# A change to a kernel

A Trainium2 kernel in raw Bass for eight cores. Each change is traced through the code before it is run; then its result is given, and at the end why.

## The inputs

From the reference program:

~~~python
D_MODEL = 1024
BATCH = 1
SEQ = 1024
DEPTH = 1
N_HEADS = 16
HEAD_DIM = 64
MIX_WIDTH = N_HEADS * HEAD_DIM
N_MIXERS = 2
SB_Q_BLOCK = 128
MOBA_BLOCK = 256
MOBA_TOPK = 3
MOBA_Q_CHUNK = 32
REL_BUCKETS = 32
REL_MAX_DIST = 128
LN_EPS = 1e-5
DEEPNORM_ALPHA = (2.0 * DEPTH) ** 0.25
DEEPNORM_BETA = (8.0 * DEPTH) ** -0.25
NEG_INF = -1e30
kernel_name = "hybrid_stickbreak_moba_deepnorm"
_drawn_inputs = setup_inputs
def setup_inputs(seed: int = 0) -> dict:
    key = jax.random.key(seed)
    kx, kin, kout, kg, kb, kr = jax.random.split(key, 6)
    x = jax.random.normal(kx, (BATCH, SEQ, D_MODEL), jnp.float32)
    w_in = jax.random.normal(kin, (DEPTH, D_MODEL, 4 * MIX_WIDTH), jnp.float32) * D_MODEL ** -0.5
    w_out = (jax.random.normal(kout, (DEPTH, MIX_WIDTH, D_MODEL), jnp.float32)
             * MIX_WIDTH ** -0.5 * DEEPNORM_BETA)
    ln_g = 1.0 + 0.02 * jax.random.normal(kg, (DEPTH, D_MODEL), jnp.float32)
    ln_b = 0.02 * jax.random.normal(kb, (DEPTH, D_MODEL), jnp.float32)
    rel_table = 0.2 * jax.random.normal(kr, (REL_BUCKETS, N_HEADS), jnp.float32)
    return {"x": x, "w_in": w_in, "w_out": w_out, "ln_g": ln_g, "ln_b": ln_b,
            "rel_table": rel_table}
def setup_inputs(seed=0):
    import zlib
    import numpy as np
    out = dict(_drawn_inputs(seed))
    spreads = {}
    factors = {}
    for name, (base, spread) in spreads.items():
        noise = np.random.default_rng([zlib.crc32(name.encode()), seed]).standard_normal(out[name].shape)
        drawn = base * np.exp(spread * noise) if base else spread * noise
        out[name] = __import__('jax').numpy.asarray(drawn.astype(out[name].dtype))
    for name, factor in factors.items():
        out[name] = (out[name] * factor).astype(out[name].dtype)
    return out
~~~

## The kernel

This version passes the check below. Parts that the changes do not touch are left out, as marked.

~~~python
from contextlib import ExitStack
import concourse.bass as bass
from concourse import mybir
F32 = mybir.dt.float32
F32R = mybir.dt.float32r
BF16 = mybir.dt.bfloat16
ALU = mybir.AluOpType
ACT = mybir.ActivationFunctionType
CORES = 8
P = 128
SEQ = 1024
DM = 1024
HEAD = 64
PAIRS = DM // (2 * HEAD)
KT = DM // P
ROWS = SEQ // CORES
LATE = ROWS // 2
HALF = SEQ // 2
QH = HALF // P
# ... lines 20 to 29 stand in the diff
PIECE_STARTS = (0, 2, 4)
PIECES = tuple(slice(a * P, b * P) for a, b in zip(PIECE_STARTS, (*PIECE_STARTS[1:], KT)))
PIECE_AFTER = {1: 1, 3: 2}
FIRST_ORDER = ((0, 0), (1, 0), (0, 1), (1, 1), (0, 2), (1, 2), (0, 3), (1, 3), (0, 4), (0, 5), (1, 4), (0, 6), (1, 5),
               (0, 7), (1, 6), (1, 7))
HALVES = (0, 1)
SAME_WEIGHTS = (0, 2, 1)
PROJ = (0, 1)
# ... lines 38 to 115 stand in the diff
        k_lo = sb("k_lo", [P, HALF], F32R)
        k_both = sb("k_both", [P, 2, HALF], F32R)
        q_diag = sb("q_diag", [P, 2, P], F32R)
# ... lines 119 to 126 stand in the diff
        wt1 = sb("wt1", [P, QH, 4, P], F32R)
        osum = sb("osum", [P, 2, ROWS])
        o_whole = sb("o_whole", [P, ROWS])
        gated = sb("gated", [P, ROWS])
        gated_hi = sb("gated_hi", [P, PAIRS, ROWS], F32R)
        gated_lo = sb("gated_lo", [P, PAIRS, ROWS], F32R)
        ident = sb("ident", [P, P])
        ident_r = sb("ident_r", [P, P], F32R)
        first = sb("first", [P, 1 + SEQ], BF16)
        stats = sb("stats", [P, 2, 6])
        moments = sb("moments", [P, 8])
# ... lines 138 to 152 stand in the diff
        x_lo_done = sem("x_lo_done")
        w_hi_done = [sem(f"w_hi_done_{n}") for n in ("qg", "k", "v")]
        w_split = [sem(f"w_split_{n}") for n in ("qg", "k", "v")]
        piece_split = sem("piece_split")
        cleared = sem("cleared")
        k_done = sem("k_done")
        v_done = sem("v_done")
        qg_done = sem("qg_done")
# ... lines 161 to 163 left out
        qg_split = sem("qg_split")
        k_hi_done = sem("k_hi_done")
        k_split = sem("k_split")
        v_hi_done = sem("v_hi_done")
        v_split = sem("v_split")
# ... lines 169 to 176 left out
        o_done = sem("o_done")
        o_moved = sem("o_moved")
        o_summed = sem("o_summed")
        o_added = sem("o_added")
        gated_parts = sem("gated_parts")
        gated_split = sem("gated_split")
        wo_hi_done = sem("wo_hi_done")
        wo_split = sem("wo_split")
        y_done = sem("y_done")
        res_hi_done = sem("res_hi_done")
        res_split = sem("res_split")
        chained = sem("chained")
        var_ready = sem("var_ready")
        root_done = sem("root_done")
        normed = sem("normed")
        stored = sem("stored")
# ... lines 193 to 222 stand in the diff
            engine.wait_ge(o_summed, 2 * p + 2)
            if p:
                engine.wait_ge(gated_parts, 2 * p)
            ops.tensor_tensor(o_whole[:, :], osum[:, 0, :], osum[:, 1, :], ALU.add).then_inc(o_added, 1)
            engine.wait_ge(o_added, p + 1)
            engine.wait_ge(qg_split, p + 1)
# ... lines 229 to 236 stand in the diff
        block = ctx.enter_context(nc.Block())
# ... lines 238 to 252 stand in the diff
                source = xT[n] if n < KT else xT_own
                sp.dma_start(x_raw[:, n % X_BUFS, :], source).then_inc(x_loaded[n % X_BUFS], 16)
            load_piece(0, 0)
            for h in HALVES:
                cols = slice(h * HALF, (h + 1) * HALF)
                sp.dma_start(x_raw[:, 0, cols], xT[0, :, cols]).then_inc(x0_loaded[h], 16)
            load_piece(1, 0)
# ... lines 260 to 292 stand in the diff
            sp.wait_ge(stored, 16 * len(STORES))
        @block.tensor
        def _(pe):
            def project_k(w_tiles, h, k, product, bank, last_product):
                w = w_tiles[product % 2][:, k * P:(k + 1) * P]
                x = (x_hi, x_hi, x_lo)[product][:, k, h * HALF:(h + 1) * HALF]
                last = k == KT - 1 and product == last_product
                mm = nc.tensor.matmul(ps[:, bank, :], w, x, start=(k == 0 and product == 0), stop=last)
                if last:
                    mm.then_inc(k_done, 1)
            def first_pairs():
                for p, k in FIRST_ORDER:
                    order = [(0, 0), (1, 0), (0, 1), (1, 1), (2, 0), (2, 1)] if k == 0 else (
                        [(product, h) for product in range(3) for h in HALVES])
                    for product, h in order:
                        if product == 0:
                            pe.wait_ge(x_hi_done, 1 + h if k == 0 else k + 2)
# ... lines 310 to 357 stand in the diff
                        x = (own_hi, own_hi, own_lo)[product][:, k, :]
                        w = (w_hi, w_lo, w_hi)[product][:, 2 * k * P:2 * (k + 1) * P]
                        last = k == KT - 1 and product == 2
                        mm = nc.tensor.matmul(ps[:, GB, 0:2 * P], x, w, start=(k == 0 and product == 0), stop=last)
                if piece == 1:
                    mm.then_inc(qg_done, 1)
            def turn_qg(p):
                if p == 0:
                    pe.wait_ge(consts_loaded, 32)
                else:
                    pe.wait_ge(qg_split, p)
# ... lines 369 to 371 left out
                mm.then_inc(qg_turned, 1)
            def scores(p, c):
                n = CHUNKS * p + c
                if c == 0:
                    pe.wait_ge(qg_split, p + 1)
                pe.wait_ge(k_split, n + 1)
# ... lines 378 to 389 left out
                mm.then_inc(z_done, 1)
            def turn(p, i):
                n = CHUNKS * p + i
                pe.wait_ge(w_ready, n + 1)
                if n >= 2:
                    pe.wait_ge(turned_split, n - 1)
                else:
                    pe.wait_ge(k_split, k_parts(1, n))
                for t in range(QH):
                    mm = nc.tensor.transpose(ps[:, turn_bank(p, i), t * P:(t + 1) * P], take[:, i, t * P:(t + 1) * P],
                                             ident[:, :])
                mm.then_inc(turned, 1)
# ... lines 402 to 423 stand in the diff
                for product in range(3):
                    g = (gated_hi, gated_hi, gated_lo)[product][:, e, :]
                    w = (wo_hi, wo_lo, wo_hi)[product][:, h, :]
                    last = e == OUT_ORDER[-1] and product == 2
                    mm = nc.tensor.matmul(ps[:, YB[h], :], g, w, start=(e == OUT_ORDER[0] and product == 0), stop=last)
                if last:
                    mm.then_inc(y_done, 1)
            def residual():
                pe.wait_ge(res_split, 1)
# ... lines 433 to 461 left out
        def _(act):
            def copy(dst, src):
                return nc.scalar.activation(dst, src, ACT.Copy)
            def x_high(n):
                act.wait_ge(x_loaded[n % X_BUFS], 16 * (n // X_BUFS + (1 if n % X_BUFS else 0)))
                dst = x_hi[:, n, :] if n < KT else own_hi[:, :, :].rearrange("p k q -> p (k q)")
# ... lines 468 to 484 stand in the diff
                    act.wait_ge(z_done, CHUNKS * p)
                bank = (TB if p == 1 else PROJ)[h]
                if h == 0:
                    copy(k_hi[:, :], ps[:, bank, :]).then_inc(k_hi_done, 1)
                else:
# ... lines 490 to 501 stand in the diff
                act.wait_ge(qg_done, p + 1)
                if p:
                    act.wait_ge(qg_turned, p)
                copy(qg[:, :], ps[:, GB, 0:2 * P]).then_inc(qg_copied, 1)
            def q_high(p):
                if p:
                    act.wait_ge(z_done, CHUNKS * p)
                    act.wait_ge(qg_split, p)
# ... lines 510 to 517 left out
                nc.scalar.activation(g_sig[:, :], ps[:, GB, 3 * P:4 * P], ACT.Sigmoid).then_inc(q_hi_done, 1)
            def sigmoids(p, c):
# ... lines 520 to 525 left out
                nc.scalar.activation(take[:, c, :], z, ACT.Sigmoid, scale=SCALE).then_inc(sigmoids_done, 1)
            def turned_high(p, i):
                act.wait_ge(turned, CHUNKS * p + i + 1)
                if p and i == 0:
                    act.wait_ge(o_done, 2 * p)
# ... lines 531 to 552 stand in the diff
            for h in HALVES:
                cols = slice(h * HALF, (h + 1) * HALF)
                act.wait_ge(x0_loaded[h], 16)
                copy(x_hi[:, 0, cols], x_raw[:, 0, cols]).then_inc(x_hi_done, 1)
            piece_high(1, 0)
# ... lines 558 to 567 stand in the diff
                elif step == "own":
# ... lines 569 to 580 stand in the diff
                    k_high(p, i)
                elif step == "v_read":
                    v_high(p, i)
                elif step == "turn_qg":
# ... lines 585 to 594 left out
        def _(dve):
            def x_low(n):
                dve.wait_ge(x_hi_done, n + 2)
                hi, lo = (x_hi[:, n, :], x_lo[:, n, :]) if n < KT else (
                    t[:, :, :].rearrange("p k q -> p (k q)") for t in (own_hi, own_lo))
                nc.vector.tensor_tensor(lo, x_raw[:, n % X_BUFS, :], hi.bitcast(F32),
                                        ALU.subtract).then_inc(x_lo_done, 1)
# ... lines 602 to 608 stand in the diff
                if h == 0:
                    dve.wait_ge(k_hi_done, CHUNKS * p + 1)
                    nc.vector.tensor_tensor(k_lo[:, :], ps[:, bank, :], k_hi[:, :].bitcast(F32),
                                            ALU.subtract).then_inc(k_split, 1)
                else:
                    for head in range(2):
                        dve.wait_ge(k_hi_done, CHUNKS * p + head + 2)
                        hi, lo = k_both[mine(head), head, :], k_both[mine(1 - head), head, :]
                        nc.vector.tensor_tensor(lo, ps[mine(head), bank, :], hi.bitcast(F32),
# ... lines 618 to 631 stand in the diff
                dve.wait_ge(sigmoids_done, n + 1)
                if n == 0:
                    dve.wait_ge(consts_loaded, 32)
                if c:
                    dve.wait_ge(carried, 2 * (p + 1))
                kept, at = keep[:, c, 0:HALF], first[:, 1 + HALF:]
                if c == 0:
                    kept, at = keep[:, 0, :], first[:, 0:1 + HALF]
                nc.vector.tensor_tensor_scan(kept, kept, at, 1.0 if c else 0.0, ALU.mult, ALU.max).then_inc(scanned, 1)
                dve.wait_ge(scanned, n + 1)
                if c == 0:
                    for head in range(2):
                        nc.vector.tensor_copy(keep[0:LATE, 1 + head, 0:1],
# ... lines 645 to 651 stand in the diff
            def turned_low(p, i):
                dve.wait_ge(turned_hi_done, CHUNKS * p + i + 1)
                hi, lo = turned_parts(i)
                src = ps[:, turn_bank(p, i), :].rearrange("p (t q) -> p t q", t=QH)
                nc.vector.tensor_tensor(lo, src, hi.bitcast(F32), ALU.subtract).then_inc(turned_split, 1)
# ... lines 657 to 668 stand in the diff
            for h in HALVES:
                cols = slice(h * HALF, (h + 1) * HALF)
                dve.wait_ge(x_hi_done, h + 1)
                nc.vector.tensor_tensor(x_lo[:, 0, cols], x_raw[:, 0, cols], x_hi[:, 0, cols].bitcast(F32),
# ... lines 673 to 688 stand in the diff
                    x_low(KT)
                elif step == "k_read":
                    k_low(p, i)
                elif step == "turn_qg":
# ... lines 693 to 704 left out
            def chain(op, between=None):
# ... lines 706 to 709 left out
                dve.wait_ge(chained, steps[0])
# ... lines 711 to 717 left out
            dve.wait_ge(ln_loaded, 48)
# ... lines 719 to 729 left out
            chain(nc.vector.tensor_tensor(r, r, c, ALU.mult))
            for cols in STORES:
                nc.vector.scalar_tensor_tensor(y[:, cols], y[:, cols], r, ln_par[:, 1, cols], ALU.mult,
                                               ALU.add).then_inc(normed, 1)
# ... lines 734 to 750 stand in the diff
    import ml_dtypes
    import numpy as np
    from concourse.bass_utils import run_bass_kernel_spmd
    x, w_in, w_out = np.asarray(x), np.asarray(w_in), np.asarray(w_out)
    rows = x[0, ::-1]
    q, k, v, g = (w_in[0].reshape(KT, P, 4, PAIRS, P)[:, :, n].transpose(2, 1, 0, 3) for n in range(4))
    shared = {
# ... lines 758 to 764 stand in the diff
        "identity": np.eye(P, dtype=np.float32),
    }
    shared = {n: np.ascontiguousarray(a) for n, a in shared.items()}
    maps = []
    for core in range(CORES):
        own = rows[core::CORES]
        place = np.arange(LATE) * CORES + core + 1
        late = np.concatenate([place, place])[:, None] == np.arange(HALF + 1)
        both = np.concatenate([place - HALF, place])[:, None] == np.arange(HALF)
        first = np.concatenate([late, both], axis=1).astype(ml_dtypes.bfloat16)
# ... lines 775 to 788 left out
    for core in range(CORES):
        y[core::CORES] = np.asarray(r.results[core]["out_y"])
    return y.reshape(1, SEQ, DM)[:, ::-1]
~~~

## The check

Each version is built for the chip and then run in the instruction-level simulator with its race detector on. The run must end, and the outputs must be finite and agree with the reference within bounds. A version can fail by a data race, a semaphore race, a deadlock, NaN or inf, wrong values, a read of memory that it has not written, or a refusal by the build. The simulator fills memory that was never written with NaN and refuses most reads of bytes that still belong to an earlier tile.

## Change 1, to the kernel above

~~~diff
--- before.py
+++ after.py
@@ -20,10 +20,11 @@
 SCALE = float(HEAD) ** -0.5
 ALPHA = 2.0 ** 0.25
 EPS = 1e-5
-QG_, K_, V_ = range(3)
-GROUP = 2
-GROUPS = PAIRS // GROUP
-V_COLS = GROUP * P
+QG_, K_, V_, WO_ = range(4)
+FIRST = 2
+V_PAIRS = 4
+GROUPS = PAIRS // V_PAIRS
+V_COLS = V_PAIRS * P
 W_COLS = (slice(0, 2 * DM), slice(2 * DM, 3 * DM), slice(3 * DM, 3 * DM + KT * V_COLS))
 W_SIZE = W_COLS[V_].stop
 UNITS = tuple(tuple(slice(a, a + DM) for a in range(whole.start, whole.stop, DM)) for whole in W_COLS)
@@ -38,78 +39,80 @@
 ZB = (2, 3)
 GB = 4
 TB = (5, 6)
-OB = (7, GB)
+OB = 7
 YB = PROJ
 X_BUFS = 4
 WARM_UP = 36
 CHUNKS = 3
-V_READS = KT // 2
+K_AFTER_TILES = {2: (0, 6), 5: (1, 2), 6: (1, 6)}
+TILES_AFTER_K = {(0, 0): 0, (1, 0): 4, (1, 4): 5}
+RAWS = 2
+SILUS = 3
 OUT_ORDER = tuple(range(PAIRS))
 STORES = (slice(0, HALF), slice(HALF, 3 * DM // 4), slice(3 * DM // 4, DM))
 def schedule():
-    steps = [("first", 0, 0), ("k_read", 0, 0), ("k_read", 0, 1), ("own", 0, 0), ("split_w", 0, (QG_, 0)),
-             ("split_w", 0, (QG_, 1)), ("split_w", 2, (K_, 0)), ("v", 0, 0), ("v", 0, 1), ("v_read", 0, 0),
-             ("v", 0, 2), ("qg", 0, 0), ("qg", 0, 1), ("v", 0, 3), ("turn_qg", 0, 0), ("v_read", 0, 1),
-             ("split_w", 1, (QG_, 0)), ("split_w", 1, (QG_, 1)), ("v", 0, 4), ("z", 0, 0), ("z", 0, 1), ("v", 0, 5),
-             ("v_read", 0, 2), ("z", 0, 2), ("k_read", 1, 0), ("k_read", 1, 1), ("qg", 1, 0), ("qg", 1, 1),
-             ("split_w", 2, (QG_, 0)), ("split_w", 2, (QG_, 1)), ("v", 0, 6), ("turn_qg", 1, 0), ("turn_w", 0, 0),
-             ("turn_read", 0, 0), ("v", 0, 7), ("v_read", 0, 3), ("turn_w", 0, 1), ("turn_read", 0, 1),
-             ("turn_w", 0, 2), ("turn_read", 0, 2), ("split_w", 1, (V_, 0)), ("split_w", 1, (V_, 1))]
-    steps += [("k", 2, (0, 0)), *values(0), ("gate", 0, 0), ("z", 1, 0), ("k", 2, (0, 1)), ("z", 1, 1), ("z", 1, 2),
-              ("qg", 2, 0), ("qg", 2, 1), ("split_w", 3, (QG_, 0)), ("split_w", 3, (QG_, 1)), ("k", 2, (1, 0)),
-              ("turn_qg", 2, 0), ("turn_w", 1, 0), ("turn_read", 1, 0), ("k_read", 2, 0), ("k", 2, (1, 1)),
-              ("k_read", 2, 1), ("turn_w", 1, 1), ("turn_read", 1, 1), ("turn_w", 1, 2), ("turn_read", 1, 2),
-              ("split_w", 3, (K_, 0)), ("z", 2, 0), ("v", 1, 0), *values(1), ("gate", 1, 0), ("z", 2, 1), ("z", 2, 2),
-              ("v", 1, 1), ("v_read", 1, 0), ("v", 1, 2), ("v", 1, 3), ("v_read", 1, 1)]
-    for p in range(3, PAIRS - 1):
-        o, g = p - 1, p // GROUP
-        next_qg = [("split_w", p + 1, (QG_, 0)), ("split_w", p + 1, (QG_, 1))]
-        next_k = [("split_w", p + 1, (K_, 0))]
-        if p % GROUP == 0:
-            steps += [("qg", p, 0), ("z", o, 1), ("qg", p, 1), ("z", o, 2)] + next_qg
-            steps += [("k", p, (0, 0)), ("k", p, (0, 1)), ("k_read", p, 0), ("turn_w", o, 0), ("turn_read", o, 0),
-                      ("turn_qg", p, 0), ("k", p, (1, 0)), ("turn_w", o, 1), ("turn_read", o, 1), ("turn_w", o, 2),
-                      ("turn_read", o, 2), ("k", p, (1, 1)), ("k_read", p, 1), *values(o), ("gate", o, 0)] + next_k
-            steps += [("z", p, 0), ("v", g, 0), ("z", p, 1), ("z", p, 2), ("v", g, 1), ("v_read", g, 0),
-                      ("v", g, 2), ("v", g, 3), ("v_read", g, 1)]
-        else:
-            steps += [("qg", p, 0), ("qg", p, 1)] + next_qg
-            steps += [("v", g, 4), ("turn_w", o, 0), ("turn_read", o, 0), ("v", g, 5), ("v_read", g, 2),
-                      ("turn_w", o, 1), ("turn_read", o, 1), ("turn_w", o, 2), ("turn_read", o, 2),
-                      ("turn_qg", p, 0), ("v", g, 6), ("v", g, 7), ("v_read", g, 3)]
-            steps += [("split_w", g + 1, (V_, 0)), ("split_w", g + 1, (V_, 1))]
-            steps += [("k", p, (0, 0)), ("values", o, 0), ("o_read", o, 0), ("k", p, (0, 1)), ("k_read", p, 0),
-                      ("values", o, 1), ("o_read", o, 1), ("gate", o, 0)]
-            steps += [("k", p, (1, 0)), ("k", p, (1, 1)), ("k_read", p, 1)] + next_k + [("z", p, 0)]
-    p, o, g = PAIRS - 1, PAIRS - 2, GROUPS - 1
-    steps += [("qg", p, 0), ("qg", p, 1), ("split_wo", 0, 0), ("split_wo", 1, 0), ("k", p, (0, 0)), ("turn_w", o, 0),
-              ("turn_read", o, 0), ("turn_qg", p, 0), ("k", p, (0, 1)), ("k_read", p, 0), ("turn_w", o, 1),
-              ("turn_read", o, 1), ("turn_w", o, 2), ("turn_read", o, 2), ("k", p, (1, 0)), ("split_wo", 3, 0),
-              ("k", p, (1, 1)), ("k_read", p, 1), ("split_wo", 4, 0), ("v", g, 4), ("z", p, 0), ("v", g, 5),
-              ("v_read", g, 2), ("z", p, 1), ("z", p, 2), ("split_wo", 2, 0), ("v", g, 6), ("split_wo", 5, 0),
-              ("turn_w", p, 0), ("v", g, 7), ("v_read", g, 3), ("turn_w", p, 1), ("split_wo", 6, 0), ("out", 0, 0),
-              ("out", 1, 0), ("values", o, 0), ("values", o, 1), ("turn_read", p, 0), ("turn_read", p, 1),
-              ("o_read", o, 0), ("o_read", o, 1), ("gate", o, 0), ("split_wo", 7, 0), ("out", 0, 1), ("out", 1, 1),
-              ("out", 2, 0), ("out", 2, 1), ("turn_w", p, 2), ("turn_read", p, 2), ("out", 3, 0), ("out", 3, 1),
-              *values(p), ("gate", p, 0), ("out", 4, 0), ("out", 4, 1), ("residual", 0, 0), ("out", 5, 0),
-              ("out", 5, 1), ("out", 6, 0), ("out", 7, 0), ("out", 6, 1), ("out", 7, 1)]
+    def split(n, part):
+        return [("split_w", n, (part, u)) for u in range(len(UNITS[part]))]
+    def turn(p, *chunks):
+        return [(step, p, i) for i in chunks for step in ("turn_w", "turn_read")]
+    def tile(g, kt):
+        return [("v", g, kt), ("v_read", g, kt)]
+    first_v = split(0, V_)
+    steps = [("first", 0, 0), *first_v[:3], ("k_read", 0, 0), ("k_read", 0, 1), first_v[3], ("own", 0, 0),
+             *split(0, QG_), *split(2, K_)]
+    steps += [*tile(0, 0), *tile(0, 1), ("qg", 0, 0), ("qg", 0, 1), *split(1, QG_), ("v", 0, 2), ("turn_qg", 0, 0),
+              ("v_read", 0, 2), *tile(0, 3), ("z", 0, 0), ("z", 0, 1), *tile(0, 4), ("z", 0, 2), ("k_read", 1, 0),
+              ("k_read", 1, 1), ("qg", 1, 0), ("qg", 1, 1), *split(2, QG_), *tile(0, 5), ("turn_qg", 1, 0),
+              *turn(0, 0, 1, 2), *tile(0, 6), ("z", 1, 0), ("z", 1, 1), *tile(0, 7), ("z", 1, 2)]
+    steps += [("k", 2, (0, 0)), ("qg", 2, 0), ("qg", 2, 1), *split(3, QG_), *values(0), ("gate", 0, 0),
+              ("k", 2, (0, 1)), ("k_read", 2, 0), ("turn_qg", 2, 0), *turn(1, 0), ("k", 2, (1, 0)), *turn(1, 1, 2),
+              ("split_w", 1, (V_, 0)), ("k", 2, (1, 1)), ("k_read", 2, 1), *values(1), ("gate", 1, 0), *split(3, K_),
+              ("z", 2, 0)]
+    for p in range(3, V_PAIRS + 1):
+        o = p - 1
+        steps += [("qg", p, 0), ("z", o, 1), ("qg", p, 1), ("z", o, 2), *split(p + 1, QG_), ("k", p, (0, 0)),
+                  ("k", p, (0, 1)), ("k_read", p, 0), *turn(o, 0), ("turn_qg", p, 0), ("k", p, (1, 0)), *turn(o, 1, 2),
+                  ("split_w", 1, (V_, 1 if p == 3 else 3)), ("k", p, (1, 1)), ("k_read", p, 1), *values(o),
+                  ("gate", o, 0), *split(p + 1, K_)] + [("split_w", 1, (V_, 2))] * (p == 3) + [("z", p, 0)]
+    steps += [("v", 1, 0), ("z", 4, 1), ("z", 4, 2), ("v_read", 1, 0), *tile(1, 1), ("qg", 5, 0), ("qg", 5, 1),
+              *split(6, QG_), *tile(1, 2), *tile(1, 3), *turn(4, 0, 1, 2), ("turn_qg", 5, 0), ("k", 5, (0, 0)),
+              ("k", 5, (0, 1)), ("k_read", 5, 0), ("k", 5, (1, 0)), ("k", 5, (1, 1)), ("k_read", 5, 1), *split(6, K_),
+              *tile(1, 4), ("z", 5, 0), *tile(1, 5), ("z", 5, 1), ("z", 5, 2), ("qg", 6, 0), ("qg", 6, 1),
+              *split(7, QG_), *tile(1, 6), ("turn_qg", 6, 0), *tile(1, 7)]
+    steps += [("k", 6, (0, 0)), *values(4), ("gate", 4, 0), ("split_wo", 0, 0), ("k", 6, (0, 1)), ("k_read", 6, 0),
+              *turn(5, 0), ("k", 6, (1, 0)), *turn(5, 1, 2), ("split_wo", 1, 0), ("k", 6, (1, 1)), ("k_read", 6, 1),
+              *values(5), ("gate", 5, 0), *split(7, K_), ("z", 6, 0)]
+    steps += [("qg", 7, 0), ("z", 6, 1), ("qg", 7, 1), ("z", 6, 2), ("split_wo", 2, 0), ("k", 7, (0, 0)),
+              ("k", 7, (0, 1)), ("k_read", 7, 0), *turn(6, 0), ("turn_qg", 7, 0), ("split_wo", 3, 0), ("k", 7, (1, 0)),
+              *turn(6, 1, 2), ("split_wo", 4, 0), ("k", 7, (1, 1)), ("k_read", 7, 1), ("z", 7, 0), *values(6),
+              ("gate", 6, 0), ("z", 7, 1), ("z", 7, 2), ("split_wo", 5, 0)]
+    steps += [("out", 0, 0), ("out", 0, 1), ("out", 1, 0), ("out", 1, 1), ("out", 2, 0), ("out", 2, 1), *turn(7, 0, 1),
+              ("out", 3, 0), ("out", 3, 1), *turn(7, 2), ("split_wo", 6, 0), ("res", 0, 0), ("out", 4, 0), ("out", 4, 1),
+              *values(7), ("gate", 7, 0), ("split_wo", 7, 0), ("residual", 0, 0), ("out", 5, 0), ("out", 5, 1),
+              ("out", 6, 0), ("out", 6, 1), ("out", 7, 0), ("out", 7, 1)]
     return steps
 def values(p):
     return [("values", p, 0), ("values", p, 1), ("o_read", p, 0), ("o_read", p, 1)]
 STEPS = schedule()
+RING = [(K_, 0, 0), (V_, 0, 0)] + [(i[0], n, i[1]) for step, n, i in STEPS if step == "split_w" and n] + [
+    (WO_, n, 0) for step, n, _ in STEPS if step == "split_wo"]
+RING_AT = {item: at for at, item in enumerate(RING)}
 def stick_breaking_rows(nc, xT, xT_own, x_own, w_qg, w_k, w_v, w_out, ln_g, ln_b, identity, first_key, out):
     with ExitStack() as ctx:
+        starts = {}
         def sb(name, shape, dt=F32):
+            starts[name] = -(-nc.sbuf_base // 32) * 32
             return ctx.enter_context(nc.sbuf_tensor(name, shape, dt))
+        def over(name, home, column, shape):
+            return nc.alloc_sbuf_tensor_at(name, shape, F32, offset=starts[home] + 4 * column)
         def sem(name):
             return ctx.enter_context(nc.semaphore(name))
         ps = ctx.enter_context(nc.psum_tensor("ps", [P, 8, HALF], F32))
-        x_raw = sb("x_raw", [P, X_BUFS, SEQ])
         x_hi = sb("x_hi", [P, KT, SEQ], F32R)
         x_lo = sb("x_lo", [P, KT, SEQ], F32R)
         own_hi = sb("own_hi", [P, KT, ROWS], F32R)
         own_lo = sb("own_lo", [P, KT, ROWS], F32R)
-        w_raw = sb("w_raw", [P, W_SIZE])
+        w_raw = sb("w_raw", [P, RAWS, DM])
         w_hi = sb("w_hi", [P, W_SIZE], F32R)
         w_lo = sb("w_lo", [P, W_SIZE], F32R)
         k_hi = sb("k_hi", [P, HALF], F32R)
@@ -119,8 +122,8 @@
         q_own = sb("q_own", [P, 2, 2, P], F32R)
         qg = sb("qg", [P, 2 * P])
         g_sig = sb("g_sig", [P, ROWS])
-        silu = sb("silu", [P, 2, ROWS])
-        vv = sb("vv", [P, KT, 2 * GROUP, 2 * HEAD], F32R)
+        silu = sb("silu", [P, SILUS, ROWS])
+        vv = sb("vv", [P, KT, 2 * V_PAIRS, 2 * HEAD], F32R)
         keep = sb("keep", [P, CHUNKS, 1 + HALF])
         take = sb("take", [P, CHUNKS, HALF])
         wt0 = sb("wt0", [P, QH, 2, P], F32R)
@@ -138,15 +141,22 @@
         vv_cols = vv[:, :, :, :].rearrange("p k h d -> p (k h d)")
         take_cols = take[:, :, :].rearrange("p c k -> p (c k)")
         k1_raw, k1_hi, k1_lo = take_cols[:, 0:DM], vv_cols[:, 0:DM], vv_cols[:, DM:2 * DM]
-        ln_par = x_raw[:, 1:3, :]
-        res = x_raw[:, 3, :]
-        y = x_raw[:, 0, :]
+        x_raw = over("x_raw", "vv", (KT - X_BUFS) * DM, [P, X_BUFS, SEQ])
+        v1_raw, v2_raw = (over(f"v{u}_raw", "vv", (u + 1) * DM, [P, DM]) for u in (1, 2))
+        v3_raw, qg0_raw = (over(name, "wt1", at * DM, [P, DM]) for at, name in enumerate(("v3_raw", "qg0_raw")))
+        qg1_raw = over("qg1_raw", "wt0", 0, [P, DM])
+        early_raw = {(V_, 1): v1_raw[:, :], (V_, 2): v2_raw[:, :], (V_, 3): v3_raw[:, :], (QG_, 0): qg0_raw[:, :],
+                     (QG_, 1): qg1_raw[:, :]}
+        ln_par = over("ln_par", "x_hi", DM, [P, 2, DM])
+        res_raw = over("res_raw", "x_hi", 3 * DM, [P, DM])
+        y = over("y", "x_lo", DM, [P, DM])
+        res = res_raw[:, :]
         res_hi, res_lo = (t[:, :, :].rearrange("p k q -> p (k q)") for t in (own_hi, own_lo))
         x0_loaded = [sem(f"x0_loaded{h}") for h in HALVES]
         x_loaded = [sem(f"x_loaded{b}") for b in range(X_BUFS)]
-        w_loaded = [[sem(f"w_loaded_{n}{u}") for u in range(len(units))] for n, units in zip(("qg", "k", "v"), UNITS)]
-        piece_loaded = [[sem(f"piece_loaded{p}{n}") for n in range(len(PIECES))] for p in range(GROUP)]
-        wo_loaded = [sem(f"wo_loaded{e}") for e in range(PAIRS)]
+        raw_loaded = [sem(f"raw_loaded{slot}") for slot in range(RAWS)]
+        early_loaded = {key: sem(f"early_loaded_{('qg', 'k', 'v')[key[0]]}{key[1]}") for key in early_raw}
+        piece_loaded = [[sem(f"piece_loaded{p}{n}") for n in range(len(PIECES))] for p in range(FIRST)]
         consts_loaded = sem("consts_loaded")
         ln_loaded = sem("ln_loaded")
         x_hi_done = sem("x_hi_done")
@@ -193,30 +203,44 @@
         def k_parts(p, h):
             return CHUNKS * p + (1, CHUNKS)[h]
         def hi_count(part, n, u):
-            return len(UNITS[part]) * n + u + 1 if part != K_ else n + 1 + GROUP * (len(PIECES) - 1)
+            return len(UNITS[part]) * n + u + 1 if part != K_ else n + 1 + FIRST * (len(PIECES) - 1)
         def wait_split(engine, part, n, u):
-            if part == K_ and n < GROUP:
-                engine.wait_ge(piece_split, GROUP * (len(PIECES) - 1) + n + 1)
+            if part == WO_:
+                engine.wait_ge(wo_split, WO_ORDER.index(n) + 1)
+            elif part == K_ and n < FIRST:
+                engine.wait_ge(piece_split, FIRST * (len(PIECES) - 1) + n + 1)
             else:
-                engine.wait_ge(w_split[part], n - GROUP + 1 if part == K_ else len(UNITS[part]) * n + u + 1)
+                engine.wait_ge(w_split[part], n - FIRST + 1 if part == K_ else len(UNITS[part]) * n + u + 1)
         def wo_parts(e):
-            if e < 3 or e == 7:
-                at = min(e, 3) * DM
-                return [halves(t[:, at:at + DM]) for t in (w_hi, w_lo)]
-            return [t[:, 2 * (e - 3):2 * (e - 3) + 2, 0:HALF] for t in (x_hi, x_lo)]
-        def wo_raw(e):
-            n = WO_PLACE.get(e, e)
-            return w_raw[:, n * DM:(n + 1) * DM]
+            if e == 7:
+                return [halves(t[:, 0, :]) for t in (x_hi, x_lo)]
+            cols = (*UNITS[V_], *UNITS[QG_], *UNITS[K_])[e]
+            return [halves(t[:, cols]) for t in (w_hi, w_lo)]
+        def raw_of(part, n, u):
+            if n == 0 and (part, u) in early_raw:
+                return early_raw[part, u]
+            return w_raw[:, RING_AT[part, n, u] % RAWS, :]
         def halves(ap):
             return ap.rearrange("p (h c) -> p h c", h=2)
+        def raw_sem(part, n, u):
+            if n == 0 and (part, u) in early_raw:
+                return early_loaded[part, u]
+            return raw_loaded[RING_AT[part, n, u] % RAWS]
+        def wait_raw(engine, part, n, u):
+            if n == 0 and (part, u) in early_raw:
+                engine.wait_ge(early_loaded[part, u], 16)
+            else:
+                at = RING_AT[part, n, u]
+                engine.wait_ge(raw_loaded[at % RAWS], 16 * (at // RAWS + at % RAWS))
         def turned_parts(i):
             tile, slot = ((wt0, 0), (wt1, 0), (wt1, 2))[i]
             return tile[:, :, slot, :], tile[:, :, slot + 1, :]
         def turn_bank(p, i):
             return TB[(CHUNKS * p + i) % 2]
         def value_tiles(j):
-            tiles = vv[:, 2 * j:2 * j + 2, :, :].rearrange("p k h d -> p (k h) d")
-            return tiles[:, :, 0:HEAD], tiles[:, :, HEAD:2 * HEAD]
+            return vv[:, j, :, 0:HEAD], vv[:, j, :, HEAD:2 * HEAD]
+        def o_cols(head):
+            return slice(2 * ROWS * head, 2 * ROWS * (head + 1))
         def mine(head):
             return slice(head * HEAD, (head + 1) * HEAD)
         def gate(engine, ops, p):
@@ -229,8 +253,8 @@
             if p:
                 engine.wait_ge(gated_split, p)
             o = o_whole[:, :]
-            ops.tensor_tensor(gated[:, :], o, silu[:, p % 2, :], ALU.mult).then_inc(gated_parts, 1)
-            ops.tensor_tensor(gated_hi[:, p, :], o, silu[:, p % 2, :], ALU.mult).then_inc(gated_parts, 1)
+            ops.tensor_tensor(gated[:, :], o, silu[:, p % SILUS, :], ALU.mult).then_inc(gated_parts, 1)
+            ops.tensor_tensor(gated_hi[:, p, :], o, silu[:, p % SILUS, :], ALU.mult).then_inc(gated_parts, 1)
             engine.wait_ge(gated_parts, 2 * p + 2)
             ops.tensor_tensor(gated_lo[:, p, :], gated[:, :], gated_hi[:, p, :].bitcast(F32),
                               ALU.subtract).then_inc(gated_split, 1)
@@ -238,15 +262,11 @@
         @block.sync
         def _(sp):
             def load_piece(p, n):
-                raw = k1_raw if p else w_raw[:, W_COLS[K_]]
+                raw = k1_raw if p else raw_of(K_, 0, 0)
                 sp.dma_start(raw[:, PIECES[n]], w_k[p, :, PIECES[n]]).then_inc(piece_loaded[p][n], 16)
-            def load_w(n, part):
-                before = GROUP - 1 if part == K_ and n == GROUP else n - 1
+            def load_w(n, part, u):
                 source = (w_qg, w_k, w_v)[part]
-                for u, cols in enumerate(UNITS[part]):
-                    if before >= 0:
-                        wait_split(sp, part, before, u)
-                    sp.dma_start(w_raw[:, cols], source[n, :, u * DM:(u + 1) * DM]).then_inc(w_loaded[part][u], 16)
+                sp.dma_start(raw_of(part, n, u), source[n, :, u * DM:(u + 1) * DM]).then_inc(raw_sem(part, n, u), 16)
             def load_x(n):
                 if n >= X_BUFS:
                     sp.wait_ge(x_lo_done, n - X_BUFS + 2)
@@ -260,33 +280,27 @@
             for n in range(1, KT):
                 load_x(n)
                 if n in PIECE_AFTER:
-                    for p in range(GROUP):
+                    for p in range(FIRST):
                         load_piece(p, PIECE_AFTER[n])
-            load_w(0, V_)
+            for u in range(len(UNITS[V_])):
+                load_w(0, V_, u)
             load_x(KT)
-            load_w(0, QG_)
+            for u in range(len(UNITS[QG_])):
+                load_w(0, QG_, u)
             sp.dma_start(ident[:, :], identity).then_inc(consts_loaded, 16)
             sp.dma_start(first[:, :], first_key).then_inc(consts_loaded, 16)
-            load_w(GROUP, K_)
-            load_w(1, QG_)
-            load_w(1, V_)
-            for p in range(GROUP, PAIRS):
-                load_w(p, QG_)
-                if p > GROUP:
-                    load_w(p, K_)
-                if p % GROUP and p < PAIRS - 1:
-                    load_w(p // GROUP + 1, V_)
-            sp.wait_ge(x_lo_done, KT + 2)
+            for at in range(RAWS, len(RING)):
+                part, n, u = RING[at]
+                wait_split(sp, *RING[at - RAWS])
+                if part == WO_:
+                    sp.dma_start(raw_of(part, n, u), w_out[n]).then_inc(raw_sem(part, n, u), 16)
+                else:
+                    load_w(n, part, u)
+            sp.wait_ge(k_done, 2 * PAIRS)
+            sp.wait_ge(v_done, KT * GROUPS)
             sp.dma_start(ln_par[:, 0, :], ln_g.broadcast_to([P, DM])).then_inc(ln_loaded, 16)
             sp.dma_start(ln_par[:, 1, :], ln_b.broadcast_to([P, DM])).then_inc(ln_loaded, 16)
             sp.dma_start(res, x_own).then_inc(ln_loaded, 16)
-            for e in (3, 4, 0, 1, 2, 5, 6, 7):
-                if e < 5:
-                    part, u = ((QG_, 0), (QG_, 1), (K_, 0), (V_, 0), (V_, 1))[e]
-                    wait_split(sp, part, (GROUPS if part == V_ else PAIRS) - 1, u)
-                else:
-                    sp.wait_ge(wo_split, WO_ORDER.index(WO_PLACE[e]) + 1)
-                sp.dma_start(wo_raw(e), w_out[e]).then_inc(wo_loaded[e], 16)
             for n, cols in enumerate(STORES):
                 sp.wait_ge(normed, n + 1)
                 sp.dma_start(out[:, cols], y[:, cols]).then_inc(stored, 16)
@@ -310,48 +324,42 @@
                         if product == 2:
                             pe.wait_ge(x_lo_done, 1 + h if k == 0 else k + 2)
                         if k in PIECE_STARTS and product < 2:
-                            pe.wait_ge(piece_split if product else w_hi_done[K_], GROUP * PIECE_STARTS.index(k) + p + 1)
+                            pe.wait_ge(piece_split if product else w_hi_done[K_], FIRST * PIECE_STARTS.index(k) + p + 1)
                         w = (k1_hi, k1_lo) if p else (w_hi[:, W_COLS[K_]], w_lo[:, W_COLS[K_]])
                         project_k(w, h, k, product, (TB if p else PROJ)[h], 2)
             def keys(p, h, piece):
                 if piece == 0:
                     wait_split(pe, K_, p, 0)
-                    if p == PAIRS - 1:
-                        pe.wait_ge(v_split, V_READS * (GROUPS - 1) + h + 1)
-                    elif p % GROUP or p == GROUP:
-                        pe.wait_ge(v_split, V_READS * ((p - 1) // GROUP) + 2 + h + 1)
+                    if p in K_AFTER_TILES:
+                        g, kt = K_AFTER_TILES[p]
+                        pe.wait_ge(v_split, KT * g + kt + h + 1)
                     else:
                         pe.wait_ge(k_split, k_parts(p - 1, h))
                 for k in range(piece * KT // 2, (piece + 1) * KT // 2):
                     for product in SAME_WEIGHTS:
                         project_k((w_hi[:, W_COLS[K_]], w_lo[:, W_COLS[K_]]), h, k, product, PROJ[h], SAME_WEIGHTS[-1])
             def project_v(g, kt):
-                if kt in (0, 2):
-                    pe.wait_ge(k_split, k_parts(GROUP * g, kt // 2))
-                elif kt in (4, 6):
-                    pe.wait_ge(v_split, V_READS * g + kt // 2 - 1)
-                    if g == GROUPS - 1:
-                        pe.wait_ge(k_split, k_parts(PAIRS - 1, kt // 2 - 2))
-                at = kt % 2 * V_COLS
+                if (g, kt - kt % 2) in TILES_AFTER_K:
+                    pe.wait_ge(k_split, k_parts(TILES_AFTER_K[g, kt - kt % 2], kt % 2))
+                else:
+                    pe.wait_ge(v_split, KT * g + kt - 1)
                 for k in range(KT):
-                    if kt == 0 and k % (KT // 2) == 0:
-                        wait_split(pe, V_, g, k // (KT // 2))
+                    if kt == 0 and k % 2 == 0:
+                        wait_split(pe, V_, g, k // 2)
                     start = W_COLS[V_].start + k * V_COLS
                     for product in range(3):
                         x = (x_hi, x_hi, x_lo)[product][:, k, kt * P:(kt + 1) * P]
                         w = (w_hi, w_lo, w_hi)[product][:, start:start + V_COLS]
-                        mm = nc.tensor.matmul(ps[:, PROJ[kt // 2 % 2], at:at + V_COLS], x, w,
-                                              start=(k == 0 and product == 0), stop=(k == KT - 1 and product == 2))
-                if kt % 2:
-                    mm.then_inc(v_done, 1)
+                        mm = nc.tensor.matmul(ps[:, PROJ[kt % 2], :], x, w, start=(k == 0 and product == 0),
+                                              stop=(k == KT - 1 and product == 2))
+                mm.then_inc(v_done, 1)
             def project_qg(p, piece):
                 if piece == 0:
                     if p == 0:
                         pe.wait_ge(x_lo_done, KT + 2)
                     else:
                         pe.wait_ge(qg_copied, p)
-                    if p >= 2:
-                        pe.wait_ge(o_summed, 2 * p - 2)
+                        pe.wait_ge(qg_split, p)
                 wait_split(pe, QG_, p, piece)
                 for k in range(piece * KT // 2, (piece + 1) * KT // 2):
                     for product in range(3):
@@ -402,22 +410,21 @@
             def values(p, head):
                 pe.wait_ge(turned_split, CHUNKS * p + 2 + head)
                 if head == 0:
-                    pe.wait_ge(v_split, V_READS * (p // GROUP + 1))
+                    pe.wait_ge(v_split, KT * (p // V_PAIRS + 1))
                     if p:
-                        pe.wait_ge(o_summed, 2 * p - 1)
-                else:
-                    pe.wait_ge(qg_split, min(p + 2, PAIRS))
-                whole = ps[:, OB[head], 0:2 * ROWS].rearrange("p (b s q) -> p b s q", b=2, s=2)
+                        pe.wait_ge(o_summed, 2 * p)
+                cols = o_cols(head)
+                whole = ps[:, OB, cols].rearrange("p (b s q) -> p b s q", b=2, s=2)
                 for n, kt in enumerate([*range(QH, KT), *range(QH)]):
                     if kt >= QH:
-                        o, w = ps[:, OB[head], 0:2 * ROWS], wt1[:, kt - QH, 2 * head:2 * head + 2, :]
+                        o, w = ps[:, OB, cols], wt1[:, kt - QH, 2 * head:2 * head + 2, :]
                     else:
                         o, w = whole[:, :, 0, :], wt0[:, kt, :, mine(head)]
-                    mm = nc.tensor.matmul(o, vv[:, kt, p % GROUP * 2 + head, :], w, start=(n == 0), stop=(n == KT - 1))
+                    mm = nc.tensor.matmul(o, vv[:, kt, p % V_PAIRS * 2 + head, :], w, start=(n == 0), stop=(n == KT - 1))
                 mm.then_inc(o_done, 1)
             def output(e, h):
                 if e == OUT_ORDER[0]:
-                    pe.wait_ge(v_split, V_READS * GROUPS - 1 + h)
+                    pe.wait_ge(k_split, k_parts(PAIRS - 1, h))
                 pe.wait_ge(gated_split, e + 1)
                 pe.wait_ge(wo_split, WO_ORDER.index(e) + 1)
                 wo_hi, wo_lo = wo_parts(e)
@@ -468,17 +475,17 @@
                 copy(dst, x_raw[:, n % X_BUFS, :]).then_inc(x_hi_done, 1)
             def piece_high(p, n):
                 act.wait_ge(piece_loaded[p][n], 16)
-                raw, hi = (k1_raw, k1_hi) if p else (t[:, W_COLS[K_]] for t in (w_raw, w_hi))
+                raw, hi = (k1_raw, k1_hi) if p else (raw_of(K_, 0, 0), w_hi[:, W_COLS[K_]])
                 copy(hi[:, PIECES[n]], raw[:, PIECES[n]]).then_inc(w_hi_done[K_], 1)
             def w_high(n, part, u):
-                act.wait_ge(w_loaded[part][u], 16 * (n + 1 - (GROUP if part == K_ else 0)))
+                wait_raw(act, part, n, u)
                 if part == QG_ and n:
                     act.wait_ge(qg_done, n)
                 elif part == K_:
-                    act.wait_ge(k_done, 2 * (n if n > GROUP else 1))
+                    act.wait_ge(k_done, 2 * (n if n > FIRST else 1))
                 elif part == V_ and n:
-                    act.wait_ge(v_done, V_READS * n)
-                copy(w_hi[:, UNITS[part][u]], w_raw[:, UNITS[part][u]]).then_inc(w_hi_done[part], 1)
+                    act.wait_ge(v_done, KT * n)
+                copy(w_hi[:, UNITS[part][u]], raw_of(part, n, u)).then_inc(w_hi_done[part], 1)
             def k_high(p, h):
                 act.wait_ge(k_done, 2 * p + h + 1)
                 if p:
@@ -490,12 +497,12 @@
                     for head in range(2):
                         copy(k_both[mine(head), head, :], ps[mine(head), bank, :]).then_inc(k_hi_done, 1)
             def v_high(g, j):
-                act.wait_ge(v_done, V_READS * g + j + 1)
+                act.wait_ge(v_done, KT * g + j + 1)
                 if j == 0:
                     if g:
-                        act.wait_ge(o_done, 2 * GROUP * g)
+                        act.wait_ge(o_done, 2 * V_PAIRS * g)
                     else:
-                        act.wait_ge(k_done, 2 * GROUP)
+                        act.wait_ge(k_done, 2 * FIRST)
                 src = ps[:, PROJ[j % 2], :].rearrange("p (n d) -> p n d", d=HEAD)
                 copy(value_tiles(j)[0], src).then_inc(v_hi_done, 1)
             def copy_qg(p):
@@ -531,22 +538,21 @@
                 src = ps[:, turn_bank(p, i), :].rearrange("p (t q) -> p t q", t=QH)
                 copy(turned_parts(i)[0], src).then_inc(turned_hi_done, 1)
             def move_o(p, head):
-                act.wait_ge(o_done, 2 * p + head + 1)
+                act.wait_ge(o_done, 2 * p + 2)
                 if p:
                     act.wait_ge(o_added, p)
                 other = mine(1 - head)
-                src = ps[other, OB[head], 0:2 * ROWS].rearrange("p (b q) -> p b q", b=2)
+                src = ps[other, OB, o_cols(head)].rearrange("p (b q) -> p b q", b=2)
                 copy(osum[mine(head), :, :], src).then_inc(o_moved, 1)
             def wo_high(e):
-                act.wait_ge(wo_loaded[e], 16)
-                if e < 2:
+                wait_raw(act, WO_, e, 0)
+                if e < 4:
+                    act.wait_ge(v_done, KT * GROUPS)
+                elif e < 6:
                     act.wait_ge(qg_done, PAIRS)
-                elif e == 7:
-                    act.wait_ge(v_done, V_READS * GROUPS)
                 else:
-                    act.wait_ge(v_done, V_READS * (GROUPS - 1) + 2)
-                    act.wait_ge(k_done, 2 * PAIRS - (0 if e == 2 else 1))
-                copy(wo_parts(e)[0], halves(wo_raw(e))).then_inc(wo_hi_done, 1)
+                    act.wait_ge(k_done, 2 * PAIRS)
+                copy(wo_parts(e)[0], halves(raw_of(WO_, e, 0))).then_inc(wo_hi_done, 1)
             act.wait_ge(cleared, 1)
             nc.scalar.activation(g_sig[:, 0:1], keep[:, 0, 0:1], ACT.Sigmoid)
             piece_high(0, 0)
@@ -558,10 +564,8 @@
             for n in range(1, KT):
                 x_high(n)
                 if n in PIECE_AFTER:
-                    for p in range(GROUP):
+                    for p in range(FIRST):
                         piece_high(p, PIECE_AFTER[n])
-            for u in range(2):
-                w_high(0, V_, u)
             for step, p, i in STEPS:
                 if step == "split_w":
                     w_high(p, *i)
@@ -569,12 +573,12 @@
                     x_high(KT)
                 elif step == "split_wo":
                     wo_high(p)
-                    if p == WO_ORDER[1]:
-                        act.wait_ge(ln_loaded, 48)
-                        act.wait_ge(consts_loaded, 32)
-                        act.wait_ge(qg_done, PAIRS)
-                        copy(ident_r[:, :], ident[:, :])
-                        nc.scalar.activation(res_hi, res, ACT.Copy, scale=ALPHA).then_inc(res_hi_done, 1)
+                elif step == "res":
+                    act.wait_ge(ln_loaded, 48)
+                    act.wait_ge(consts_loaded, 32)
+                    act.wait_ge(qg_done, PAIRS)
+                    copy(ident_r[:, :], ident[:, :])
+                    nc.scalar.activation(res_hi, res, ACT.Copy, scale=ALPHA).then_inc(res_hi_done, 1)
                 elif step == "qg" and i == 1:
                     copy_qg(p)
                 elif step == "k_read":
@@ -602,7 +606,7 @@
             def w_low(n, part, u):
                 dve.wait_ge(w_hi_done[part], hi_count(part, n, u))
                 cols = UNITS[part][u]
-                nc.vector.tensor_tensor(w_lo[:, cols], w_raw[:, cols], w_hi[:, cols].bitcast(F32),
+                nc.vector.tensor_tensor(w_lo[:, cols], raw_of(part, n, u), w_hi[:, cols].bitcast(F32),
                                         ALU.subtract).then_inc(w_split[part], 1)
             def k_low(p, h):
                 bank = (TB if p == 1 else PROJ)[h]
@@ -618,14 +622,14 @@
                                                 ALU.subtract).then_inc(k_split, 1)
             def q_low(p):
                 dve.wait_ge(q_hi_done, p + 1)
-                if p >= 2:
-                    dve.wait_ge(gated_parts, 2 * (p - 1))
+                if p >= SILUS:
+                    dve.wait_ge(gated_parts, 2 * (p - SILUS + 1))
                 for head in range(2):
                     src, hi = ps[mine(head), GB, 2 * P:3 * P], q_own[mine(head), head, 0, :].bitcast(F32)
                     nc.vector.tensor_tensor(q_diag[mine(head), 1, mine(head)], src[:, 0:LATE], hi[:, 0:LATE],
                                             ALU.subtract)
                     nc.vector.tensor_tensor(q_own[mine(head), head, 1, :], src, hi, ALU.subtract)
-                nc.vector.tensor_tensor(silu[:, p % 2, :], ps[:, GB, 3 * P:4 * P], g_sig[:, :],
+                nc.vector.tensor_tensor(silu[:, p % SILUS, :], ps[:, GB, 3 * P:4 * P], g_sig[:, :],
                                         ALU.mult).then_inc(qg_split, 1)
             def weights(p, c):
                 n = CHUNKS * p + c
@@ -645,7 +649,7 @@
                                               keep[mine(head), 0, HALF:]).then_inc(carried, 1)
                 nc.vector.tensor_tensor(take[:, c, :], take[:, c, :], keep[:, c, 0:HALF], ALU.mult).then_inc(w_ready, 1)
             def v_low(g, j):
-                dve.wait_ge(v_hi_done, V_READS * g + j + 1)
+                dve.wait_ge(v_hi_done, KT * g + j + 1)
                 hi, lo = value_tiles(j)
                 src = ps[:, PROJ[j % 2], :].rearrange("p (n d) -> p n d", d=HEAD)
                 nc.vector.tensor_tensor(lo, src, hi.bitcast(F32), ALU.subtract).then_inc(v_split, 1)
@@ -657,12 +661,12 @@
             def sum_o(p, head):
                 dve.wait_ge(o_moved, 2 * p + head + 1)
                 o = osum[mine(head), :, :]
-                src = ps[mine(head), OB[head], 0:2 * ROWS].rearrange("p (b q) -> p b q", b=2)
+                src = ps[mine(head), OB, o_cols(head)].rearrange("p (b q) -> p b q", b=2)
                 nc.vector.tensor_tensor(o, src, o, ALU.add).then_inc(o_summed, 1)
             def wo_low(e):
                 dve.wait_ge(wo_hi_done, WO_ORDER.index(e) + 1)
                 hi, lo = wo_parts(e)
-                nc.vector.tensor_tensor(lo, halves(wo_raw(e)), hi.bitcast(F32), ALU.subtract).then_inc(wo_split, 1)
+                nc.vector.tensor_tensor(lo, halves(raw_of(WO_, e, 0)), hi.bitcast(F32), ALU.subtract).then_inc(wo_split, 1)
             nc.vector.memset(keep[:, :, 0:1], 0.0)
             nc.vector.memset(q_diag[:, :, :].bitcast(F32), 0.0).then_inc(cleared, 1)
             nc.vector.memset(q_own[:, :, 1, :].bitcast(F32), 0.0).then_inc(cleared, 1)
@@ -673,16 +677,14 @@
                                         ALU.subtract).then_inc(x_lo_done, 1)
             for n in range(1, KT):
                 x_low(n)
-            for u in range(2):
-                w_low(0, V_, u)
             dve.wait_ge(cleared, 2)
             for step, p, i in STEPS:
                 if step == "split_wo":
                     wo_low(p)
-                    if p == WO_ORDER[1]:
-                        dve.wait_ge(res_hi_done, 1)
-                        nc.vector.scalar_tensor_tensor(res_lo, res, ALPHA, res_hi.bitcast(F32), ALU.mult,
-                                                       ALU.subtract).then_inc(res_split, 1)
+                elif step == "res":
+                    dve.wait_ge(res_hi_done, 1)
+                    nc.vector.scalar_tensor_tensor(res_lo, res, ALPHA, res_hi.bitcast(F32), ALU.mult,
+                                                   ALU.subtract).then_inc(res_split, 1)
                 elif step == "split_w":
                     w_low(p, *i)
                 elif step == "own":
@@ -734,17 +736,16 @@
         @block.gpsimd
         def _(pool):
             def piece_low(p, n):
-                pool.wait_ge(w_hi_done[K_], GROUP * n + p + 1)
-                raw, hi, lo = (k1_raw, k1_hi, k1_lo) if p else (t[:, W_COLS[K_]] for t in (w_raw, w_hi, w_lo))
+                pool.wait_ge(w_hi_done[K_], FIRST * n + p + 1)
+                raw, hi, lo = (k1_raw, k1_hi, k1_lo) if p else (raw_of(K_, 0, 0), w_hi[:, W_COLS[K_]], w_lo[:, W_COLS[K_]])
                 nc.gpsimd.tensor_tensor(lo[:, PIECES[n]], raw[:, PIECES[n]], hi[:, PIECES[n]].bitcast(F32),
                                         ALU.subtract).then_inc(piece_split, 1)
             for n in range(len(PIECES)):
-                for p in range(GROUP):
+                for p in range(FIRST):
                     piece_low(p, n)
             for step, p, i in STEPS:
                 if step == "gate" and p < PAIRS - 1:
                     gate(pool, nc.gpsimd, p)
-WO_PLACE = {5: 0, 6: 1, 7: 2}
 WO_ORDER = [p for step, p, _ in STEPS if step == "split_wo"]
 def kernel(x, w_in, w_out, ln_g, ln_b, rel_table):
     import concourse.bacc as bacc
@@ -758,7 +759,7 @@
         "xT": rows.T.reshape(KT, P, SEQ),
         "w_qg": np.concatenate([q, g], axis=3).reshape(PAIRS, P, 2 * DM),
         "w_k": k.reshape(PAIRS, P, DM),
-        "w_v": v.reshape(GROUPS, GROUP, P, KT, P).transpose(0, 2, 3, 1, 4).reshape(GROUPS, P, KT * V_COLS),
+        "w_v": v.reshape(GROUPS, V_PAIRS, P, KT, P).transpose(0, 2, 3, 1, 4).reshape(GROUPS, P, KT * V_COLS),
         "w_out": w_out[0].reshape(PAIRS, P, DM),
         "ln_g": np.asarray(ln_g),
         "ln_b": np.asarray(ln_b),
~~~

### Trace

1. The hunks in order.
 - Constants: `WO_`, `FIRST = 2`, `V_PAIRS = 4`, so GROUPS = 2, V_COLS = 512, and UNITS has lengths 2, 1, 4.
 - `OB = 7` becomes a single bank, SILUS = 3, RAWS = 2.
 - `schedule()` is rewritten, and `RING`/`RING_AT` are added.
 - SBUF: `w_raw` shrinks to two DM slots. `x_raw`, `ln_par`, `res_raw`, `y` and the early weight buffers become overlays on vv, wt0, wt1, x_hi and x_lo.
 - Semaphores: `raw_loaded[2]` and `early_loaded` replace `w_loaded`/`wo_loaded`.
 - Helpers: `wait_split`, `wo_parts`, `raw_of`, `raw_sem`, `wait_raw`, `o_cols`.
 - sync: a ring loop replaces the per-part loads, and the ln loads wait on PE counts.
 - PE: waits of keys, project_v, project_qg, values and output. ACT/DVE: v counts, move_o, wo_high, and a separate "res" step. Pool: renamed operands.
 - Host: `w_v` regrouped by four pairs.

2. Space. Bytes per partition from the printed tensors: x_hi and x_lo 65536, own 8192, w_raw 8192, w_hi and w_lo 57344, k_hi/k_lo/k_both/q_diag/q_own 11264, qg and g_sig 1536, silu 1536, vv 32768. That is 186368. Then keep 6156 (about 6176 padded), take 6144, wt 12288, osum/o_whole/gated 2048, gated parts 8192, ident pair 1024, first, stats and moments about 2176. The total is about 224416. The old total by the same sum is 4608 less, about 219808. The Trainium skill's SBUF page gives 229376 active and about 212992 after DMA scratch. The passing version already exceeds the latter, so that full reservation is evidently not applied. A smaller reservation cannot be excluded, but the sum fits the active size.

3. Do the overlays destroy live data? vv is 8 DM columns.
 - k1_hi and k1_lo hold columns 0 to 2 DM, v1_raw and v2_raw hold 2 to 4 DM, x_raw holds 4 to 8 DM.
 - `v_high(0, 0)` waits `k_done, 2 * FIRST` = 4, so PE has finished with k1.
 - Tile 2 is written after v_done 3. PE's tile 0 waited on all four V splits, so DVE has read v1_raw and v2_raw by then.
 - Tile 4 is x_raw slot 0, last used by xT_own (n = 8). PE's qg(0,0) waited `x_lo_done, KT + 2`, and it precedes v(0,2) on PE.
 - v3_raw and qg0_raw fill wt1, and qg1_raw fills wt0. The turns of pair 0 come after qg(0), which waited on those splits.
 These placements close.

4. Late overlays. ln_par and res_raw take x_hi tiles 1 to 3, and y takes x_lo tile 1. The sync engine waits `k_done, 2 * PAIRS` and `v_done, KT * GROUPS` = 16, which covers PE's last x reads. `wo_parts(7)` uses tile 0 only. Closed.

5. One bank for both heads: head 0 uses columns 0:256 of bank 7 and head 1 uses 256:512. Head 1's start matmul clears the bits of the bank but not its data, and head 0's group has ended. `move_o` now waits `2 * p + 2`, so no reader overlaps PE, and the next pair waits `o_summed, 2 * p`. Closed.

6. PE waits on v tiles. v(0,0) waits k_split of pair 0, half 0; v(0,1) its half 1; v(0,2) waits v_split 1. v(1,0) waits k_split of pair 4 and v(1,4) of pair 5; both reads precede them in STEPS. keys(2) waits v_split 7 and 8, keys(5) waits 11 and 12, keys(6) waits 15 and 16, all from tiles listed earlier. `v_high(1, 0)` waits o_done 8, met by values(3), also earlier. No cycle here.

7. Ring counts. RING[0] = K0 and RING[1] = V0. The split_w items with n > 0 are QG 1..7 (14), K 2..7 (6) and V 1 (4), 24 in all, at indices 2..25. K0 is counted on piece_loaded, so index 2 is the first load on raw_loaded[0]: `16 * (at // RAWS + at % RAWS)` gives 16. Index 3 gives 32, the second on slot 1 after V0. The counts are right.

8. Does the ring's order match the order of its consumers? The list is all split_w items in STEPS order, then `[(WO_, n, 0) for step, n, _ in STEPS if step == "split_wo"]`. The last split_w in STEPS is `*split(7, K_)`, so index 25 is K7, 26 is WO0 and 27 is WO1. But STEPS reads:
 `("split_wo", 0, 0), ("k", 6, (0, 1)) ... ("split_wo", 1, 0), ("k", 6, (1, 1)) ... *values(5), ("gate", 5, 0), *split(7, K_)`.
 Both WO0 and WO1 are consumed before K7, although the ring loads them after it.

9. Following that with two slots.
 - at = 25: K7 goes into slot 1 after RING[23] is split. Its predecessors are consumed earlier, so it loads.
 - at = 26: WO0 goes into slot 0 and waits for the split of RING[24], the second unit of QG7. `split(7, QG_)` stands before split_wo 0, so this passes and ACT completes `wo_high(0)` once v_done reaches 16, which v(1,7) supplies earlier.
 - at = 27: WO1 needs slot 1, held by K7. The sync engine executes `wait_split(sp, *RING[25])`, that is `w_split[K_]` ≥ 7 − 2 + 1 = 6.
 - Only `w_low` on K items increments that semaphore. K2 to K6 give 5, and the sixth is K7.

10. Can the sixth come? DVE's `w_low(7, K_, 0)` waits w_hi_done[K_] ≥ 7 + 1 + 4 = 12: six pieces plus K2 to K7. The twelfth is ACT's `w_high(7, K_, 0)`. ACT walks STEPS in order and first meets `wo_high(1)`, whose `wait_raw` asks raw_loaded[1] ≥ 16 · (13 + 1) = 224. Slot 1's loads at indices 1, 3, ..., 25 number 13 and give 208. The 14th is WO1 itself. So ACT waits on WO1's DMA, the sync engine waits on K7's low part, and K7's high part sits behind ACT's wait. DVE is also held at `wo_low(1)` before it reaches K7. No other queue increments either semaphore, so the cycle holds on every schedule.

11. Remaining places. wo_high's waits on v_done, qg_done and k_done match the regions in `wo_parts`. silu with three slots waits gated_parts 2(p − 2), which protects its reuse. The host's `w_v` regroups by four pairs, matching V_COLS = 512. No fault there.

12. Weighing: the ring-order cycle is certain and involves ACT, DVE and sync around pair 6. Nothing found earlier stops the run or races; the only competing risk is a build refusal for space from step 2. The forecast is a deadlock, met at `wo_high(1)` against K7's slot.

Verdict before the run: it deadlocks (chance of passing: 3 in 100).

### Result

The version failed with a data race.

~~~text
PsumBankConflict: PSUM bank conflict (core 0): DVE READ(ps) and the earlier Activation READ(ps) both use PSUM bank 7, partitions 0-31, and nothing orders them: the earlier instruction is Activation instruction #78 and engine DVE is only synchronized with Activation instructions through #77.
Prior Instruction I-2017 : ACT Activation wait:S[o_done]>=2 out=[dt.float32@osum_set+16384:[[256, 64], [1, 256]]] in=[dt.float32@ps_set+3840:[[4096, 64], [1, 256]], 0, 1, 0] func=ActivationFunctionType.Copy  update:S[o_moved]++1
Current Instruction I-2517 : DVE TensorTensor wait:S[o_moved]>=1 out=[dt.float32@osum_set:[[256, 64], [1, 256]]] in=[dt.float32@ps_set+3584:[[4096, 64], [1, 256]], dt.float32@osum_set:[[256, 64], [1, 256]]] op=AluOpType.add  update:S[o_summed]++1
~~~

## Trying a fix

The message names two reads of bank 7, partitions 0-31: DVE I-2517, waiting `S[o_moved]>=1`, and Activation I-2017, waiting `S[o_done]>=2`. I-2017 reads from column 256 into osum partitions from 64, so it is `move_o(0, 1)`; I-2517 is `sum_o(0, 0)`. Its count of 1 comes from `move_o(0, 0)`, while `move_o(0, 1)` still reads `mine(0)`. Separate banks hid this until `OB = 7`; step 5 compared readers only with PE. `sum_o` has to wait for both moves, `2 * p + 2`; ACT needs nothing from DVE between them. The fault of steps 8 to 10 lies behind this one: `RING` puts WO0 and WO1 after K7, while `STEPS` consumes them before it. Building `RING` in one pass over `STEPS` gives WO0, WO1, K7 and keeps both slots.

~~~diff
--- before.py
+++ after.py
@@ -95,6 +95,6 @@
     return [("values", p, 0), ("values", p, 1), ("o_read", p, 0), ("o_read", p, 1)]
 STEPS = schedule()
-RING = [(K_, 0, 0), (V_, 0, 0)] + [(i[0], n, i[1]) for step, n, i in STEPS if step == "split_w" and n] + [
-    (WO_, n, 0) for step, n, _ in STEPS if step == "split_wo"]
+RING = [(K_, 0, 0), (V_, 0, 0)] + [(WO_, n, 0) if step == "split_wo" else (i[0], n, i[1]) for step, n, i in STEPS
+                                   if step == "split_wo" or (step == "split_w" and n)]
 RING_AT = {item: at for at, item in enumerate(RING)}
 def stick_breaking_rows(nc, xT, xT_own, x_own, w_qg, w_k, w_v, w_out, ln_g, ln_b, identity, first_key, out):
@@ -660,5 +660,5 @@
                 nc.vector.tensor_tensor(lo, src, hi.bitcast(F32), ALU.subtract).then_inc(turned_split, 1)
             def sum_o(p, head):
-                dve.wait_ge(o_moved, 2 * p + head + 1)
+                dve.wait_ge(o_moved, 2 * p + 2)
                 o = osum[mine(head), :, :]
                 src = ps[mine(head), OB, o_cols(head)].rearrange("p (b q) -> p b q", b=2)
~~~

Both ACT reads of bank 7 now precede either DVE read, and PE returns only after `o_summed`. In the ring WO0, WO1 and K7 stand at 25, 26 and 27; each load waits for an item consumed earlier, and the count formula follows the index, so WO1 expects 208 on slot 0. WO7 waits only for WO5, before the "res" step. No space is added. The remaining risk is a further race in late pairs, or in a left-out wait of `scores` or `sigmoids`. Chance of passing: 84 in 100.

The patched version passed the check.

The run confirms the two hunks together; the patched version was not run on a chip. The wait cures the race: it gives up only the overlap of `sum_o(p, 0)` with `move_o(p, 1)`, which one bank forbids. The second sum already waited for that count. No run met the ring's deadlock or tested its hunk alone, so that hunk rests on the code; it keeps two slots and all items. No other place to mend shows in the printed lines.

## Why change 1 failed

The rule is the Trainium skill's PSUM page's: two engines may not use one bank and 32-partition quadrant at once, two reads on disjoint columns included. Before the change head 1 lay in bank `GB`, so a sum released by the first move shared no bank with the second. For the ring, a load that reuses a slot may wait only for an item that its consumers reach before the item being loaded and before every item loaded later; otherwise a queue that runs in `STEPS` order waits on itself.

A chip would be harmed when the two reads overlap. The page measures `PSUM_COLLISION` and wrong data for colliding readers. Here the first move's completion lets ACT's second move and DVE's sum run together.

The trace in hindsight. Step 5 went wrong at "Closed". Its "so no reader overlaps PE" holds, but it never set ACT's reads against DVE's. The printed `sum_o` wait, `o_moved, 2 * p + head + 1`, with `other = mine(1 - head)` in `move_o`, shows the gap: head 0's sum and head 1's move share partitions 0-63 of bank 7. Step 11's "No fault there" did not visit `sum_o` either.

Steps 7 to 10 recount correctly: 24 items, K7 at 25, WO1 at 27, 224 against 208. The deadlock follows from the code but no run met it, since the race in pair 0 stopped the simulator before pair 6. The patched version lacks it: its `RING` takes both kinds of item in `STEPS` order.

Step 12's "the only competing risk is a build refusal" was false: the race comes before the deadlock that it forecast. The verdict was right that the version fails and wrong about how. For this build, step 2's doubt about space is settled, since a program was produced and run.

To carry over. When a change packs tensors from separate PSUM banks into one, recheck every pair of accesses by two different engines among PE, ACT and DVE, by bank and 32-partition quadrant, reads against reads included. A per-half semaphore count that was enough for two banks may leave such a pair unordered.
